# A change to a kernel

A Trainium2 kernel in raw Bass. Each change is traced through the code before it is run; then its result is given, and at the end why.

## The inputs

From the reference program:

~~~python
D_MODEL = 1024
BATCH = 1
SEQ = 512
DEPTH = 2
N_MIXERS = 2
N_CONV = (DEPTH + 1) // 2
N_ATTN = DEPTH // 2
CONV_WIDTH = 31
N_HEADS = 16
HEAD_DIM = D_MODEL // N_HEADS
BLOCK_Q = 128
PEER_HEADS = 8
PEER_DQ = 256
PEER_DQH = PEER_DQ // 2
N_KEYS = 128
N_EXPERTS = N_KEYS * N_KEYS
PEER_TOPK = 16
PEER_CHUNK = 128
ADA_CHUNKS = 6
EPS = 1e-6
kernel_name = 'hybrid_conv_stickbreak_peer_adaln'
_drawn_inputs = setup_inputs
def setup_inputs(seed: int = 0) -> dict:
    key = jax.random.key(seed)
    ks = jax.random.split(key, 24)
    D = D_MODEL
    n = jax.random.normal
    f = jnp.float32
    inv = D ** -0.5
    return {
        'x': n(ks[0], (BATCH, SEQ, D), f),
        'c': n(ks[1], (BATCH, D), f),
        'ada_w': n(ks[2], (DEPTH, D, ADA_CHUNKS * D), f) * (0.5 * inv),
        'ada_b': n(ks[3], (DEPTH, ADA_CHUNKS * D), f) * 0.01,
        'norm_mix_g': 1.0 + 0.02 * n(ks[4], (DEPTH, D), f),
        'norm_ffn_g': 1.0 + 0.02 * n(ks[5], (DEPTH, D), f),
        'cv_w_in': n(ks[6], (N_CONV, D, 2 * D), f) * inv,
        'cv_b_in': n(ks[7], (N_CONV, 2 * D), f) * 0.01,
        'cv_w_dw': n(ks[8], (N_CONV, CONV_WIDTH, D), f) * CONV_WIDTH ** -0.5,
        'cv_b_dw': n(ks[9], (N_CONV, D), f) * 0.01,
        'cv_ln_g': 1.0 + 0.02 * n(ks[10], (N_CONV, D), f),
        'cv_ln_b': n(ks[11], (N_CONV, D), f) * 0.01,
        'cv_w_out': n(ks[12], (N_CONV, D, D), f) * inv,
        'cv_b_out': n(ks[13], (N_CONV, D), f) * 0.01,
        'sb_w_qkv': n(ks[14], (N_ATTN, D, 3 * N_HEADS * HEAD_DIM), f) * inv,
        'sb_w_o': n(ks[15], (N_ATTN, N_HEADS * HEAD_DIM, D), f) * (N_HEADS * HEAD_DIM) ** -0.5,
        'pk_w_q': n(ks[16], (DEPTH, D, PEER_HEADS * PEER_DQ), f) * inv,
        'pk_keys': n(ks[17], (DEPTH, PEER_HEADS, 2, N_KEYS, PEER_DQH), f) * PEER_DQH ** -0.5,
        'pk_u': n(ks[18], (DEPTH, N_EXPERTS, D), f) * inv,
        'pk_v': n(ks[19], (DEPTH, N_EXPERTS, D), f),
        'final_g': 1.0 + 0.02 * n(ks[20], (D,), f),
    }
def setup_inputs(seed=0):
    import zlib
    import numpy as np
    out = dict(_drawn_inputs(seed))
    spreads = {}
    factors = {'norm_mix_g': 2.736,
     'cv_b_in': 4.221,
     'cv_b_dw': 3.205,
     'cv_ln_g': 2.922,
     'cv_ln_b': 4.126,
     'cv_b_out': 3.014,
     'final_g': 2.939}
    for name, (base, spread) in spreads.items():
        noise = np.random.default_rng([zlib.crc32(name.encode()), seed]).standard_normal(out[name].shape)
        drawn = base * np.exp(spread * noise) if base else spread * noise
        out[name] = __import__('jax').numpy.asarray(drawn.astype(out[name].dtype))
    for name, factor in factors.items():
        out[name] = (out[name] * factor).astype(out[name].dtype)
    return out
~~~

## The kernel

This version passes the check below. Parts that the changes do not touch are left out, as marked.

~~~python
from contextlib import ExitStack, contextmanager
import concourse.bass as bass
from concourse import mybir
F32 = mybir.dt.float32
I32 = mybir.dt.int32
U32 = mybir.dt.uint32
ALU = mybir.AluOpType
ACT = mybir.ActivationFunctionType
AX = mybir.AxisListType
P = 128
D = 1024
SEQ = 512
DEPTH = 2
KB = D // P
TILES = SEQ // P
HALF = 2 * P
WIDTH = 31
HEADS = 16
HD = D // HEADS
PAIRS = HEADS // 2
PH = 8
# ... lines 22 to 44 left out
for _name, _n in (("c", KB), ("g_mix", DEPTH * KB), ("g_ffn", DEPTH * KB), ("b_in", 2 * KB), ("w_dw", KB * WIDTH),
                  ("b_dw", KB), ("ln_g", KB), ("ln_b", KB)):
# ... lines 47 to 49 left out
ADA_CHUNKS = 6 * D // NC
STRIP = 32
STRIPS = P // STRIP
# ... lines 53 to 68 stand in the diff
SH1, SC1, G1, SH2, SC2, G2 = range(0, ADA_CHUNKS, D // NC)
class Steps:
    def __init__(self, engine, sem, met):
        self.engine, self.sem, self.met, self.count, self.static = engine, sem, met, 0, 0
    def apart(self):
        self.engine.sem_inc(self.met, 1)
# ... lines 75 to 84 left out
    def free(self, instruction):
        instruction.then_inc(self.sem, 1)
        self.count = self.count + 1
        self.static += 1
    def settle(self):
        self.engine.wait_ge(self.sem, self.count)
# ... lines 91 to 99 left out
def build(nc, a, out):
    with ExitStack() as ctx:
# ... lines 102 to 109 left out
        g1_row, sh2_row, sc2_row = (mod_rows[:, i * D:(i + 1) * D] for i in range(3))
# ... lines 111 to 114 left out
        h_rows = sb("h_rows", [P, 2, D])
# ... lines 116 to 124 left out
        ident = sb("ident", [P, P])
# ... lines 126 to 134 left out
        rstd = sb("rstd", [P, 2, 2])
# ... lines 136 to 153 left out
        xn = scratch[:, 0:D]
# ... lines 155 to 180 left out
        c_ts = [region[:, 4336 + i * 2048:6384 + i * 2048].rearrange("p (k t) -> p k t", k=KB) for i in range(2)]
        ln_rstd = region[:, 8432:8688]
        b_out_row = region[0:1, 8704:9728]
# ... lines 184 to 192 left out
        mid = [ps("mid0"), ps("mid1")]
# ... lines 194 to 200 left out
        def col(name, i=None, n=1):
            at, size = COLS[name]
            return cols[:, at:at + size] if i is None else cols[:, i + at:i + at + n]
# ... lines 204 to 213 left out
        acc_full, acc_free, ada_used = sem("acc_full"), sem("acc_free"), sem("ada_used")
# ... lines 215 to 217 left out
        root_ready, rstd_ready, xn_ready, xn_t_full, h_t_ready, h_rows_ready = map(
            sem, ("root_ready", "rstd_ready", "xn_ready", "xn_t_full", "h_t_ready", "h_rows_ready"))
        conv_ready, mean_full, centred, squared, var_full, dev_ready, normed, silu_ready = map(
            sem, ("conv_ready", "mean_full", "centred", "squared", "var_full", "dev_ready", "normed", "silu_ready"))
        scores_full, scores_ready = map(sem, ("scores_full", "scores_ready"))
        found, looked_up, best_ready, exp_ready, picks_ready = map(
            sem, ("found", "looked_up", "best_ready", "exp_ready", "picks_ready"))
# ... lines 225 to 241 left out
        CREDIT = 2
# ... lines 243 to 245 left out
        def free(stage, l, h, i):
            return CREDIT + NUMBER[stage, l, h, i] + 1
        def half_no(l, h):
# ... lines 249 to 254 stand in the diff
        block = ctx.enter_context(nc.Block())
        def dense_no(l, g, i=0):
            return (l * ROUNDS + g) * ROUND + i
        @block.sync
        def _(sp):
            sp.dma_start(cols[:, :], a["cols"]).then_inc(cols_in, 16)
            src = {("ada", 0): a["ada0"], ("ada", 1): a["ada1"], ("glu", 0): a["w_in"], ("out", 0): a["w_out"],
                   ("pk", 0): a["pk0"], ("qkv", 1): a["w_qkv"], ("out", 1): a["w_o"], ("pk", 1): a["pk1"]}
# ... lines 263 to 275 left out
            def load_late():
                for n in range(LATE):
# ... lines 278 to 281 left out
                    sp.dma_start(weights[:, n % 2, :], a["ada1"][ADA_CHUNKS - LATE + n, :, :]).then_inc(late_in[n % 2], 16)
            def tables(l):
# ... lines 284 to 288 left out
                for s in range(2):
                    if l == 0:
                        sp.wait_ge(late_used, LATE - 1 + s)
# ... lines 292 to 314 left out
            for n in range(len(CHAIN)):
# ... lines 316 to 319 left out
                if at == ("glu", 0, 0, 1):
                    sp.dma_start(sub_keys, a["keys0"]).then_inc(keys_in, 16)
                    sp.dma_start(b_out_row, a["b_out"].rearrange("(o n) -> o n", o=1)).then_inc(b_out_in, 16)
# ... lines 323 to 343 left out
        def _(pool):
# ... lines 345 to 360 left out
            pool.sem_inc(u_used, U_CREDIT)
            pool.sem_inc(v_used, V_CREDIT)
# ... lines 363 to 387 left out
            def look_up(l, h, head):
                number = PK[l, h] + head
                tt_op, ts_op, copy = nc.gpsimd.tensor_tensor, nc.gpsimd.tensor_scalar, nc.gpsimd.tensor_copy
                chosen = chosen_of[h]
                here = slice(head * TOPK, (head + 1) * TOPK)
                pool.wait_ge(found, number + 1)
# ... lines 394 to 409 left out
                pool.wait_ge(looked_up, number + 1)
            for q in range(2 * DEPTH):
                if q % 2 == 0:
# ... lines 413 to 416 left out
                    pool.wait_ge(scores_full, PK[l, 1] + 8)
# ... lines 418 to 426 left out
        def _(pe):
            pe.sem_inc(acc_free, CREDIT)
            pe.sem_inc(scores_ready, CREDIT)
            pe.sem_inc(gates_ready, CREDIT)
            pe.sem_inc(gates_full, CREDIT)
            pe.wait_ge(consts_ready, 1)
            def chunk_in(stage, l, h, i):
                n, m = NUMBER[stage, l, h, i], NUMBER[stage, l, h, i]
                pe.wait_ge(weights_in[n % 2], 16 * (n // 2 + 1))
                pe.wait_ge(acc_free, m + 1)
                return weights[:, n % 2, :], acc[m % 2]
            def by_token(stage, l, h, i, lhs, bias=None):
                w, to = chunk_in(stage, l, h, i)
                for tt in range(2):
                    if bias is not None:
                        nc.tensor.matmul(to[:, tt * NC:(tt + 1) * NC], ones_row[0:1, :], bias[0:1, i * NC:(i + 1) * NC],
                                         start=True, stop=False)
                    for k in range(KB):
                        last = nc.tensor.matmul(to[:, tt * NC:(tt + 1) * NC], lhs(k, tt), w[:, k * NC:(k + 1) * NC],
                                                start=k == 0 and bias is None, stop=k == KB - 1)
                last.then_inc(acc_full, 1)
            def by_channel(stage, l, h, i):
                w, to = chunk_in(stage, l, h, i)
                for c in range(2):
                    for k in range(KB):
# ... lines 452 to 467 stand in the diff
            def ada_chunk(n, chunk, to, first):
                window = STRIP - 1 - n
                for k in range(KB):
# ... lines 471 to 475 left out
            def beside(stage, l, h, i):
                for layer, n in BESIDE.get((stage, l, h, i), ()):
                    at = OF_ADA[layer, n]
                    pe.wait_ge(ada_in[at % 2], 16 * (at // 2 + 1))
                    ada_chunk(n, ada_slots[at % 2], out_e[1 - layer], n == (0 if layer else NOW)).then_inc(ada_used, 1)
            def ada_bias_in(part, to):
                pe.wait_ge(bias_in, 32 if part == 2 else 16)
                nc.tensor.matmul(to[:, 0:NC], ident[0:ADA_CHUNKS, :], ada_bias[:, :], start=False, stop=True
# ... lines 484 to 503 left out
            def means(h, pairs):
                for i in pairs:
                    pe.wait_ge(conv_ready, h * (KB // 2) + i + 1)
                    for k in (2 * i, 2 * i + 1):
                        last = nc.tensor.matmul(mean, ones_mean[:, :], c_ts[h][:, k, :], start=k == 0, stop=k == KB - 1)
                if i == KB // 2 - 1:
                    last.then_inc(mean_full, 1)
            def variance(h):
                for k in range(KB):
                    if k % (KB // 2) == 0:
                        pe.wait_ge(squared, 2 * h + k // (KB // 2) + 1)
                    last = nc.tensor.matmul(var, ones_mean[:, :], c_sq[:, k, :], start=k == 0, stop=k == KB - 1)
# ... lines 516 to 525 stand in the diff
                pe.wait_ge(scores_ready, n + 1)
                for tt in range(2):
                    for c in range(2):
                        at = tt * 2 * NK + c * NK
# ... lines 530 to 546 stand in the diff
                else:
                    by_token("qkv", 1, h, 8 + j, lambda k, tt: columns_of[h][:, k, tt * P:(tt + 1) * P])
            def first_attention():
                def logits(pair):
                    if pair % 2 == 0:
                        pe.wait_ge(acc_free, free("qkv", 1, 0, 4 + pair // 2))
                    if pair:
                        pe.wait_ge(sigs_ready, 4 * pair)
                    for tt in range(2):
                        n = (tt + 1) * P
                        for e in range(2):
                            rows = slice(e * HD, (e + 1) * HD)
                            nc.tensor.matmul(out_e[2 * e][:, tt * P:tt * P + n], q_t[rows, pair, tt * P:(tt + 1) * P],
                                             keys_t[rows, pair, 0:n], start=True, stop=True, tile_position=(e * HD, 0)
# ... lines 561 to 571 left out
                def pair_out(pair):
                    if pair % 2 == 0:
                        pe.wait_ge(acc_free, free("qkv", 1, 0, 8 + pair // 2))
# ... lines 575 to 595 left out
            def second_attention():
                pe.wait_ge(acc_free, free("qkv", 1, 1, QKV[-1]))
                def logits(pair):
                    if pair:
                        pe.wait_ge(sigs_ready, UNITS + 4 * pair)
                    for tt in range(2):
                        for e in range(2):
                            rows = slice(e * HD, (e + 1) * HD)
# ... lines 604 to 641 left out
            def peer(l):
                pe.wait_ge(scores_ready, PK[l, 1] + PH + CREDIT)
                pe.wait_ge(looked_up, PK[l, 0] + PH)
# ... lines 645 to 695 left out
                pe.wait_ge(gates_ready, (l * ROUNDS + 1) * GROUPS + CREDIT)
# ... lines 697 to 716 left out
            spread_columns(0, mid[0])
            norm(0, 0, 0)
            normed_columns(0, 0, 0)
            for i in range(8):
                if i == 6:
                    norm(0, 1, 0)
                by_channel("glu", 0, 0, i)
                beside("glu", 0, 0, i)
            ada_bias_in(1, out_e[1])
            normed_columns(0, 1, 0)
            for i in range(8):
                by_channel("glu", 0, 1, i)
                beside("glu", 0, 1, i)
                if i == 1:
                    spread_columns(1, mid[1])
                if 2 <= i < 6:
# ... lines 733 to 751 stand in the diff
            ada_bias_in(2, out_e[0])
            spread_columns(2, acc[1])
            peer(0)
            norm(1, 1, 0)
            normed_columns(1, 1, 0)
            project(1, 0, 1)
            norm(1, 0, 0)
            project(1, 0, 2)
            normed_columns(1, 0, 0)
            for kind in range(3):
                project(0, 0, kind)
            spread_rows(1, range(8), out_e)
            first_attention()
# ... lines 765 to 770 stand in the diff
                        project(1, j, kind)
            second_attention()
# ... lines 773 to 778 stand in the diff
            steps = Steps(act, act_steps, None)
            act.wait_ge(consts_ready, 1)
            act.wait_ge(cols_in, 16)
            nc.scalar.activation(c_act[:, :], col("c"), ACT.Silu).then_inc(c_silu_ready, 1)
            def roots(h, t, ready=lambda tt: None):
                for tt in range(2):
# ... lines 785 to 792 stand in the diff
                elif l == 0:
                    act.wait_ge(x_in, 16)
# ... lines 795 to 808 stand in the diff
                            k = 4 * g + j
                            last = nc.scalar.activation(columns_of[h][:, k, tt * P:(tt + 1) * P], mid[g][:, j * P:(j + 1) * P],
                                                        ACT.Identity, scale=mod_cols[:, 2 * which + 1, k:k + 1],
                                                        bias=mod_cols[:, 2 * which, k:k + 1])
                    last.then_inc(h_t_ready, 1)
            def spread_rows(l, halves, banks):
                rows = [g1_row, sh2_row, sc2_row, g2_row]
                for i in halves:
                    act.wait_ge(rows_full, 8 * l + i + 1)
                    nc.scalar.activation(rows[i // 2][:, i % 2 * 512:(i % 2 + 1) * 512], banks[i % len(banks)][:, :], ACT.Copy
                                         ).then_inc(rows_ready, 1)
            def glu(h, i):
                m = NUMBER["glu", 0, h, i]
                act.wait_ge(acc_full, full("glu", 0, h, i))
                nc.scalar.activation(c_ts[h][:, i, :], acc[m % 2][:, HALF:2 * HALF], ACT.Sigmoid, bias=col("b_in", KB + i))
                nc.scalar.activation(u_t[:, i, PAST + h * HALF:PAST + (h + 1) * HALF], acc[m % 2][:, 0:HALF], ACT.Identity,
                                     bias=col("b_in", i)).then_inc(acc_free, 1)
            def square_dev(h):
                for n, blocks in enumerate(quarters):
                    act.wait_ge(centred, 2 * h + n + 1)
                    nc.scalar.activation(c_sq[:, blocks, :], c_ts[h][:, blocks, :], ACT.Square).then_inc(squared, 1)
            def deviation(h):
# ... lines 831 to 841 stand in the diff
                act.wait_ge(acc_full, full("qkv", 1, h, i))
                two = acc[m % 2][:, :].rearrange("p (c t) -> p c t", c=2)
                to = (q_t[:, 2 * j:2 * j + 2, :], keys_t[:, 2 * j:2 * j + 2, h * HALF:(h + 1) * HALF],
                      values[:, 2 * h:2 * h + 2, j * NC:(j + 1) * NC])[kind]
                nc.scalar.activation(to, two, ACT.Copy).then_inc(acc_free, 1)
            def first_attention():
                def sigmoids(pair):
                    for e in range(2):
                        for tt in range(2):
                            n = (tt + 1) * P
                            act.wait_ge(z_full, 4 * pair + 3 + e)
                            for to, sign in ((stay_of, -1), (beta_of, 1)):
                                last = nc.scalar.activation(to[pair % 2][:, e, tt, 0:n], out_e[2 * e][:, tt * P:tt * P + n], ACT.Sigmoid,
                                                            scale=sign * HD ** -0.5)
# ... lines 856 to 864 left out
                def pair_out(pair):
                    act.wait_ge(o_full, pair + 1)
                    nc.scalar.activation(q_t[:, pair, :], mid[pair % 2][:, 0:HALF], ACT.Copy).then_inc(o_ready, 1)
# ... lines 868 to 877 left out
            def second_attention():
                def sigmoids(pair):
                    for e in range(2):
                        for tt in range(2):
                            n = keys_seen(tt)
                            act.wait_ge(z_full, UNITS + 4 * pair + 2 * tt + e + 1)
                            for to, sign in ((stay_of, -1), (beta_of, 1)):
                                last = nc.scalar.activation(to[pair % 2][:, e, tt, 0:n], out_e[2 * e + tt][:, 0:n], ACT.Sigmoid,
                                                            scale=sign * HD ** -0.5)
# ... lines 887 to 895 left out
                def pair_out(pair):
                    act.wait_ge(o_full, PAIRS + pair + 1)
                    nc.scalar.activation(q_t[:, pair, :], mid[0][:, 0:HALF], ACT.Copy).then_inc(o_ready, 1)
                act.wait_ge(looked_up, PK[1, 0] + PH)
# ... lines 900 to 907 left out
            def take_q(l, h, i):
                act.wait_ge(acc_full, full("pk", l, h, i))
                nc.scalar.activation(qs[:, i % 2, :], acc[NUMBER["pk", l, h, i] % 2][:, :], ACT.Copy).then_inc(acc_free, 1)
            def take_scores(l, h, i):
# ... lines 912 to 925 stand in the diff
                    act.wait_ge(best_ready, j + 1)
                    nc.scalar.activation(pick_gate[:, h, tt, :], pick_gate[:, h, tt, :], ACT.Exp).then_inc(exp_ready, 1)
# ... lines 928 to 931 left out
            def peer(l):
                act.wait_ge(picks_t_full, l + 1)
                act.wait_ge(h_rows_ready, 2 * l + 2)
                nc.scalar.activation(pick_t[:, 0:2, :].rearrange("p m t -> p (m t)"), mid[0][:, :], ACT.Copy)
                nc.scalar.activation(pick_t[:, 2, :], mid[1][:, 0:HALF], ACT.Copy).then_inc(picks_t_ready, 1)
                exps(l, 1)
                def take_gates(g, i, s):
                    act.wait_ge(gates_full, i * 2 + ((l * ROUNDS + g) * GROUPS + s + 1 + CREDIT))
                    if g == 0:
                        for c, bank in enumerate(first_banks[s]):
# ... lines 942 to 954 left out
                for g in range(ROUNDS):
                    q = 2 * l + g
                    def blocks(b):
# ... lines 958 to 962 left out
                    with act.Fori(0, BATCHES - 1) as b:
                        blocks(b)
                        row_gelu(q, b + 1)
                    blocks(BATCHES - 1)
                    if g == 0:
                        row_gelu(q + 1, 0)
            def ada(part):
                act.wait_ge(ada_full, part + 1)
                nc.scalar.activation(ada_rows[:, :], out_e[part % 2][:, 0:NC], ACT.Copy).then_inc(ada_ready, 1)
# ... lines 972 to 974 left out
            norm(0, 0, 0)
            for i in range(4):
                glu(0, i)
            norm(0, 1, 0)
            for i in range(4, 8):
# ... lines 980 to 999 stand in the diff
            peer(0)
            squares(1, 1, 0)
            norm(1, 1, 0)
            squares(1, 0, 0)
            norm(1, 0, 0)
# ... lines 1005 to 1011 left out
            norm(1, 0, 1)
            select(1, 0)
# ... lines 1014 to 1023 left out
            for t in LAST:
                act.wait_ge(*((x_gather, DEPTH) if t >= 2 else (x_dense, 2 * DEPTH - 1 + t)))
                steps(nc.scalar.activation(xn[:, :], x[:, t, :], ACT.Square, accum_out=sumsq[:, t // 2, t % 2:t % 2 + 1]))
                nc.scalar.activation(root[:, t // 2, t % 2:t % 2 + 1], sumsq[:, t // 2, t % 2:t % 2 + 1], ACT.Sqrt, scale=1.0 / D,
                                     bias=eps_col[:, :]).then_inc(last_root_ready, 1)
        @block.vector
        def _(dve):
            steps = Steps(dve, dve_steps, dve_waits_met)
            tt_op, ts_op = nc.vector.tensor_tensor, nc.vector.tensor_scalar
# ... lines 1033 to 1035 left out
            def reciprocal_root(l, h, which):
                dve.wait_ge(root_ready, norm_no(l, h, which, 0) // 2 + 1)
                nc.vector.reciprocal(rstd[:, h, :], root[:, h, :]).then_inc(rstd_ready, 1)
            def spread_columns(part):
                dve.wait_ge(cols_full, part + 1)
                columns = (mid[0], mid[1], acc[1])[part][:, 0:2 * ADA_CHUNKS].rearrange("p (c m k) -> p m k c", c=2, m=6)
# ... lines 1042 to 1045 left out
                for to, _, g in norms:
                    last = stt_op(out=mod_cols[:, to + 1, :], in0=mod_cols[:, to + 1, :], scalar=1.0,
                                  in1=col(g, part // 2 * KB, KB), op0=ALU.add, op1=ALU.mult)
                last.then_inc(mod_ready, 1)
            def scale_row(l):
                dve.wait_ge(rows_ready, 8 * (l + 1))
                dve.wait_ge(g_ffn_in, 16 * (l + 1))
# ... lines 1053 to 1064 stand in the diff
                            g1_row[:, at].unsqueeze(1).to_broadcast([P, 2, NC]), ALU.mult))
                to = x[:, 2 * h:2 * h + 2, at]
                tt_op(to, to, both, ALU.add).then_inc(acc_free, 1)
                dve.wait_ge(acc_free, free("out", l, h, i))
            def conv(h, i, taps):
                if taps[0] == 0:
                    for k in (2 * i, 2 * i + 1):
                        dve.wait_ge(acc_free, free("glu", 0, h, k))
                    now = u_t[:, 2 * i:2 * i + 2, PAST + h * HALF:PAST + (h + 1) * HALF]
                    steps(tt_op(now, now, c_ts[h][:, 2 * i:2 * i + 2, :], ALU.mult))
                for j in taps:
                    for k in (2 * i, 2 * i + 1):
                        to = c_ts[h][:, k, :]
                        seen = u_t[:, k, h * HALF + j:h * HALF + j + HALF]
                        tap = col("w_dw", k * WIDTH + j)
                        if j == 0:
                            steps.behind(ts_op(to, seen, tap, col("b_dw", k), ALU.mult, ALU.add))
                        else:
                            steps.behind(stt_op(out=to, in0=seen, scalar=tap, in1=to, op0=ALU.mult, op1=ALU.add))
                steps.settle()
                if taps[-1] == WIDTH - 1:
                    dve.sem_inc(conv_ready, 1)
# ... lines 1087 to 1092 left out
            def normalise(h):
                dve.wait_ge(dev_ready, h + 1)
                steps(nc.vector.reciprocal(ln_rstd, ln_rstd))
                for blocks in quarters:
                    tt_op(c_ts[h][:, blocks, :], c_ts[h][:, blocks, :], ln_rstd.unsqueeze(1).to_broadcast(wide), ALU.mult
                          ).then_inc(normed, 1)
            def attention(h):
                def head_weights(head, par, e):
                    keys = [(2 * h + tt + 1) * P for tt in range(2)]
                    stay, beta = stay_of[par], beta_of[par]
                    for tt, n in enumerate(keys):
                        dve.wait_ge(sigs_ready, head * 2 + (h * UNITS + tt + 1))
# ... lines 1105 to 1111 left out
                    for tt, n in enumerate(keys):
                        if tt:
                            steps.settle()
                        tt_op(beta[:, e, tt, 0:n - 1], beta[:, e, tt, 0:n - 1], stay[:, e, tt, 1:n], ALU.mult).then_inc(a_ready, 1)
# ... lines 1116 to 1119 left out
            def split_places():
                steps.behind(ts_op(sixteenth[:, :, :], best_i[:, :, :], 4, None, ALU.logical_shift_right))
                steps.behind(ts_op(quarter[:, :, :], best_i[:, :, :], 2, None, ALU.logical_shift_right))
                steps.behind(ts_op(low_bits[:, :, :], best_i[:, :, :], float(MANY * TOPK), float(TOPK - FEW), ALU.is_lt, ALU.mult))
# ... lines 1124 to 1128 left out
            def choose(h, number):
                if number:
                    dve.wait_ge(looked_up, number)
# ... lines 1132 to 1138 stand in the diff
                cand = [r[:, 0:CAND] for r in sums]
                max_, max_index, replace = nc.vector.max, nc.vector.max_index, nc.vector.match_replace
                eights = [slice(head * TOPK + 8 * i, head * TOPK + 8 * i + 8) for i in range(2)]
# ... lines 1142 to 1145 left out
                def list_(tt, c):
                    at = head * (2 * NK) + c * NK
                    return scores[h][:, tt, at:at + NK]
                def sums_of(rows, n, at):
                    both_sums = rank_room[h][:, 2 * NK:4 * NK].rearrange("p (t n) -> p t n", t=2)[:, :, at:at + len(rows) * n]
                    steps.behind(tt_op(both_sums.rearrange("p t (i k) -> p t i k", k=n),
                                       top[:, :, 0, rows[0]:rows[-1] + 1].unsqueeze(3).to_broadcast([P, 2, len(rows), n]),
                                       top[:, :, 1, 0:n].unsqueeze(2).to_broadcast([P, 2, len(rows), n]), ALU.add))
# ... lines 1154 to 1177 stand in the diff
                both_apart(lambda tt: replace(out=left[tt], in_to_replace=pick_gate[:, h, tt, eights[0]], in_values=cand[tt],
                                              imm_value=LOWEST))
                both_apart(lambda tt: max_(pick_gate[:, h, tt, eights[1]], left[tt]))
                both_apart(lambda tt: max_index(best_i[:, tt, 8:16], pick_gate[:, h, tt, eights[1]], left[tt]))
            def less_best(l, h):
                steps.settle()
                split_places()
                steps.settle()
                join_places()
                steps.settle()
                choose(h, PK[l, h] + PH - 1)
                steps.settle()
                dve.sem_inc(found, 1)
                for tt in range(2):
                    gates = pick_gate[:, h, tt, :].rearrange("p (h k) -> p h k", h=PH)
# ... lines 1193 to 1207 left out
            def dots_done(q, b):
                dve.wait_ge(u_used, (b + q * BATCHES) * BATCH + (BATCH + U_CREDIT))
                dve.sem_inc(dots_ready, 1)
            def weigh(q, b):
                dve.wait_ge(gelu_ready, b + (q * BATCHES + 1))
                at = bass.ds(b * BATCH, BATCH)
                tt_op(acts[:, at], acts[:, at], pick_gate[:, 1, q % 2, at], ALU.mult).then_inc(acts_ready, 1)
                dve.wait_ge(acts_ready, b + (q * BATCHES + 1))
            def v_add(q, b, r):
# ... lines 1217 to 1219 left out
                stt_op(out=y[:, :], in0=v_rows[:, r % VR, :], scalar=acts[:, bass.ds(b * BATCH + r, 1)], in1=y[:, :],
                       op0=ALU.mult, op1=ALU.add).then_inc(v_used, 1)
# ... lines 1222 to 1225 left out
            def peer(l):
# ... lines 1227 to 1238 left out
                dve.wait_ge(h_rows_ready, 2 * l + 2)
# ... lines 1240 to 1248 left out
                for g in range(ROUNDS):
                    q = 2 * l + g
                    steps(nc.vector.memset(y[:, :], 0.0))
                    dve.wait_ge(gates_ready, (l * ROUNDS + g + 1) * GROUPS + CREDIT)
                    def four(b, after):
                        weigh(q, b)
                        for n in range(PER_BATCH):
# ... lines 1256 to 1262 left out
                            tt_op(e_now, e_now, gate, ALU.mult).then_inc(e_act_ready, 1)
# ... lines 1264 to 1275 left out
                    dve.wait_ge(gates_full, (l + 1) * ROUNDS * GROUPS + CREDIT)
                    for c in range(2):
                        add_gather(g, c)
                dve.sem_inc(x_gather, 1)
            def add_dense(l, tt):
                dve.wait_ge(vtab_used, (l + 1) * NK)
                for c in range(2):
                    steps.behind(tt_op(y_tmps[:, c, :], out_e[2 * tt + c][:, :], g2_row[:, c * 512:(c + 1) * 512], ALU.mult))
                for c in range(2):
                    half = slice(c * 512, (c + 1) * 512)
                    steps.behind(tt_op(x[:, tt, half], x[:, tt, half], y_tmps[:, c, :], ALU.add))
                steps.settle()
                dve.sem_inc(x_dense, 1)
# ... lines 1289 to 1291 left out
            nc.vector.tensor_reduce(strips[:, :], ident[:, :].rearrange("p (j m) -> p m j", j=STRIPS), axis=AX.X, op=ALU.add
                                    ).then_inc(strips_ready, 1)
            reciprocal_root(0, 0, 0)
# ... lines 1295 to 1337 stand in the diff
            spread_columns(2)
            peer(0)
            add_dense(0, 0)
# ... lines 1341 to 1345 left out
            for i in range(4):
                residual(1, 0, i)
            reciprocal_root(1, 0, 1)
            for head in range(PH):
                rank(1, 0, head)
            less_best(1, 0)
            softmax(1, 0)
            attention(1)
# ... lines 1354 to 1363 stand in the diff
            add_dense(1, 1)
            dve.wait_ge(final_in, 16)
            for n, t in enumerate(LAST):
                dve.wait_ge(last_root_ready, n + 1)
                steps(nc.vector.reciprocal(rstd[:, t // 2, t % 2:t % 2 + 1], root[:, t // 2, t % 2:t % 2 + 1]))
                stt_op(out=x[:, t, :], in0=x[:, t, :], scalar=rstd[:, t // 2, t % 2:t % 2 + 1], in1=final_row, op0=ALU.mult,
                       op1=ALU.mult).then_inc(out_ready, 1)
def kernel(**inputs):
# ... lines 1372 to 1375 left out
    def chunked(w):
        n = w.shape[1]
        return np.ascontiguousarray(w.reshape(KB, P, n // NC, NC).transpose(2, 1, 0, 3)).reshape(n // NC, P, CHUNK)
# ... lines 1379 to 1406 left out
~~~

## The check

Each version is built for the chip and then run in the instruction-level simulator with its race detector on. The run must end, and the outputs must be finite and agree with the reference within bounds. A version can fail by a data race, a semaphore race, a deadlock, NaN or inf, wrong values, a read of memory that it has not written, or a refusal by the build. The simulator fills memory that was never written with NaN and refuses most reads of bytes that still belong to an earlier tile.

## Change 1, to the kernel above

~~~diff
--- before.py
+++ after.py
@@ -53,16 +53,18 @@
 NOW = 8
 QKV = [kind * 4 + j for j in range(4) for kind in range(3)]
 AHEAD = (4, 8)
+FIRST = 6
 CHAIN = ([("glu", 0, h, i) for h in range(2) for i in range(8)] +
-         [(c, 0, h, i) for h in range(2) for c, k in (("out", 4), ("pk", 8)) for i in range(k)] +
+         [(c, 0, h, i) for c, h, k in (("out", 0, range(4)), ("pk", 0, range(FIRST)), ("out", 1, range(4)),
+                                       ("pk", 0, range(FIRST, 8)), ("pk", 1, range(8))) for i in k] +
          [("qkv", 1, 1, i) for i in AHEAD] +
          [(c, 1, h, i) for h in range(2) for c, k in (("qkv", QKV), ("out", range(4)), ("pk", range(8)))
           for i in k if not (c == "qkv" and h and i in AHEAD)])
 NUMBER = {_c: _n for _n, _c in enumerate(CHAIN)}
-LATE = 8
+LATE = 12
 BESIDE = ({("glu", 0, 0, _i): [(0, NOW + 2 * _i), (0, NOW + 2 * _i + 1)] for _i in range(8)} |
-          {("out", 0, 0, _i): [(1, _i)] for _i in range(3)} | {("out", 0, 0, 3): [(1, _i) for _i in range(3, 8)]} |
-          {("pk", 0, 0, 4 + _i): [(1, 8 + _i)] for _i in range(4)} | {("out", 0, 1, 3): [(1, 12 + _i) for _i in range(4)]})
+          {("out", 0, 0, _i): [(1, _i)] for _i in range(3)} | {("out", 0, 0, 3): [(1, 3), (1, 4)]} |
+          {("pk", 0, 0, _i): [(1, 5 + _i)] for _i in range(FIRST)} | {("pk", 0, 0, 6): [(1, 11)]})
 AHEAD_AT = NUMBER["qkv", 1, 1, AHEAD[0]]
 ADA = [_a for _c in CHAIN for _a in BESIDE.get(_c, ())]
 OF_ADA = {_a: _n for _n, _a in enumerate(ADA)}
@@ -249,6 +251,8 @@
             return 2 * l + h
         def norm_no(l, h, which, tt):
             return ((l * 2 + which) * 2 + (1 - h if l and not which else h)) * 2 + tt
+        def normed_rows(h, which, tt):
+            return h_rows[:, tt, :] if which and h else xn
         N_NORMS = 4 * 2 * DEPTH
         PK = {(l, h): half_no(l, h) * 8 for l in range(DEPTH) for h in range(2)}
         quarters = [slice(0, KB // 2), slice(KB // 2, KB)]
@@ -452,16 +456,19 @@
                         last = nc.tensor.matmul(to[:, c * HALF:(c + 1) * HALF], w[:, k * NC + c * P:k * NC + (c + 1) * P],
                                                 columns_of[h][:, k, :], start=k == 0, stop=k == KB - 1)
                 last.then_inc(acc_full, 1)
-            def norm(l, h, which):
+            def norm(l, h, which, between=None):
                 for tt in range(2):
                     n = norm_no(l, h, which, tt)
+                    if tt and between:
+                        between()
                     pe.wait_ge(xn_ready, n + 1)
                     if n:
                         pe.wait_ge(h_t_ready, n)
+                    rows = normed_rows(h, which, tt)
                     for g in range(2):
                         for j in range(4):
                             k = 4 * g + j
-                            last = nc.tensor.transpose(mid[g][:, j * P:(j + 1) * P], xn[:, k * P:(k + 1) * P], ident[:, :])
+                            last = nc.tensor.transpose(mid[g][:, j * P:(j + 1) * P], rows[:, k * P:(k + 1) * P], ident[:, :])
                         last.then_inc(xn_t_full, 1)
             def normed_columns(l, h, which):
                 pe.wait_ge(h_t_ready, norm_no(l, h, which, 1) + 1)
@@ -516,10 +523,14 @@
                 last.then_inc(var_full, 1)
             def conv_out(h, i):
                 if i == 0:
-                    pe.wait_ge(silu_ready, h + 1)
+                    pe.wait_ge(silu_ready, 2 * h + 1)
                     if h == 0:
                         pe.wait_ge(b_out_in, 16)
-                by_token("out", 0, h, i, lambda k, tt: c_ts[h][:, k, tt * P:(tt + 1) * P], b_out_row)
+                def lhs(k, tt):
+                    if (i, tt, k) == (0, 0, KB // 2):
+                        pe.wait_ge(silu_ready, 2 * h + 2)
+                    return c_ts[h][:, k, tt * P:(tt + 1) * P]
+                by_token("out", 0, h, i, lhs, b_out_row)
             def score(l, h, i):
                 n = i + PK[l, h]
                 pe.wait_ge(acc_free, free("pk", l, h, i))
@@ -530,17 +541,21 @@
                         last = nc.tensor.matmul(mid[i % 2][:, at:at + NK], qs[:, i % 2, c * HALF + tt * P:c * HALF + (tt + 1) * P],
                                                 sub_keys[:, i * (2 * NK) + c * NK:i * (2 * NK) + (c + 1) * NK], start=True, stop=True)
                 last.then_inc(scores_full, 1)
-            def select(l, h, between={}):
+            def select(l, h, heads=range(PH), between={}):
                 normed_columns(l, h, 1)
                 pe.wait_ge(keys_in, 16 * (l + 1))
-                for i in range(PH):
+                for i in heads:
                     by_channel("pk", l, h, i)
                     beside("pk", l, h, i)
-                    if i:
-                        score(l, h, i - 1)
+                    if i != 1:
+                        score(l, h, max(i - 1, 0))
                     if i in between:
                         between[i]()
-                score(l, h, PH - 1)
+            def last_query():
+                by_channel("pk", 0, 0, PH - 1)
+                pe.wait_ge(h_t_ready, norm_no(0, 1, 1, 0) + 1)
+                score(0, 0, PH - 2)
+                pe.wait_ge(scores_ready, PK[0, 0] + PH - 1 + CREDIT)
             def project(h, j, kind):
                 if kind < 2:
                     by_channel("qkv", 1, h, kind * 4 + j)
@@ -733,19 +748,24 @@
                     spread_rows(0, (2 * i - 4, 2 * i - 3), out_e[2:4])
                 if i == 4:
                     means(0, range(4))
-                if i == 6:
+                if i == 5:
                     pe.wait_ge(rows_ready, 8)
                     variance(0)
             for i in range(4):
                 conv_out(0, i)
                 beside("out", 0, 0, i)
             norm(0, 0, 1)
-            select(0, 0, {4: lambda: means(1, range(4)), 6: lambda: variance(1)})
+            select(0, 0, range(FIRST), {1: lambda: means(1, range(3)), 2: lambda: means(1, (3,)), 4: lambda: variance(1)})
             for i in range(4):
                 conv_out(1, i)
-                beside("out", 0, 1, i)
-            norm(0, 1, 1)
+                if i == 0:
+                    score(0, 0, FIRST - 1)
+            by_channel("pk", 0, 0, FIRST)
+            beside("pk", 0, 0, FIRST)
+            norm(0, 1, 1, last_query)
+            score(0, 0, PH - 1)
             select(0, 1)
+            score(0, 1, PH - 1)
             for n in range(LATE):
                 pe.wait_ge(late_in[n % 2], 16 * (n // 2 + 1))
                 ada_chunk(ADA_CHUNKS - LATE + n, weights[:, n % 2, :], out_e[0], False).then_inc(late_used, 1)
@@ -765,6 +785,7 @@
             attention_out(0)
             norm(1, 0, 1)
             select(1, 0)
+            score(1, 0, PH - 1)
             for j in range(4):
                 for kind in range(3):
                     if kind * 4 + j not in AHEAD:
@@ -773,6 +794,7 @@
             attention_out(1)
             norm(1, 1, 1)
             select(1, 1)
+            score(1, 1, PH - 1)
             peer(1)
         @block.scalar
         def _(act):
@@ -785,8 +807,8 @@
                     ready(tt)
                     steps(nc.scalar.activation(xn[:, :], x[:, t + tt, :], ACT.Square, accum_out=sumsq[:, h, tt:tt + 1]))
                 nc.scalar.activation(root[:, h, :], sumsq[:, h, :], ACT.Sqrt, scale=1.0 / D, bias=eps_col[:, :]).then_inc(root_ready, 1)
-            def scaled(h, tt):
-                nc.scalar.activation(xn[:, :], x[:, 2 * h + tt, :], ACT.Copy, scale=rstd[:, h, tt:tt + 1]).then_inc(xn_ready, 1)
+            def scaled(h, which, tt):
+                nc.scalar.activation(normed_rows(h, which, tt), x[:, 2 * h + tt, :], ACT.Copy, scale=rstd[:, h, tt:tt + 1]).then_inc(xn_ready, 1)
             def squares(l, h, which):
                 if which:
                     act.wait_ge(acc_free, free("out", l, h, 3))
@@ -795,14 +817,14 @@
                 elif h:
                     act.wait_ge(x_gather, l)
                 roots(h, 2 * h, (lambda tt: act.wait_ge(x_dense, 2 * l - 1 + tt)) if l and not (which or h) else lambda tt: None)
-            def norm(l, h, which):
+            def norm(l, h, which, between=None):
                 act.wait_ge(mod_ready, 3 if l else 1 + which)
                 act.wait_ge(rstd_ready, norm_no(l, h, which, 0) // 2 + 1)
                 for tt in range(2):
                     n = norm_no(l, h, which, tt)
-                    if which and h and tt:
-                        act.wait_ge(h_rows_ready, 2 * l + 1)
-                    scaled(h, tt)
+                    scaled(h, which, tt)
+                    if tt and between:
+                        between()
                     for g in range(2):
                         act.wait_ge(xn_t_full, 2 * n + g + 1)
                         for j in range(4):
@@ -831,11 +853,12 @@
                 act.wait_ge(var_full, h + 1)
                 nc.scalar.activation(ln_rstd, var, ACT.Sqrt, bias=eps_col[:, :]).then_inc(dev_ready, 1)
             def silu(h):
-                for k in range(KB):
-                    if k % (KB // 2) == 0:
-                        act.wait_ge(normed, 2 * h + k // (KB // 2) + 1)
-                    last = nc.scalar.activation(c_ts[h][:, k, :], c_ts[h][:, k, :], ACT.Silu, scale=col("ln_g", k), bias=col("ln_b", k))
-                last.then_inc(silu_ready, 1)
+                for n, blocks in enumerate(quarters):
+                    act.wait_ge(normed, 2 * h + n + 1)
+                    for k in range(blocks.start, blocks.stop):
+                        last = nc.scalar.activation(c_ts[h][:, k, :], c_ts[h][:, k, :], ACT.Silu, scale=col("ln_g", k),
+                                                    bias=col("ln_b", k))
+                    last.then_inc(silu_ready, 1)
             def take(h, j, kind):
                 i = kind * 4 + j
                 m = NUMBER["qkv", 1, h, i]
@@ -912,14 +935,18 @@
                 act.wait_ge(scores_full, PK[l, h] + i + 1)
                 nc.scalar.activation(scores[h][:, :, i * (2 * NK):(i + 1) * (2 * NK)],
                                      mid[i % 2][:, :].rearrange("p (t n) -> p t n", t=2), ACT.Copy).then_inc(scores_ready, 1)
-            def select(l, h, between={}):
-                for i in range(PH):
+            def select(l, h, heads=range(PH), between={}):
+                for i in heads:
                     take_q(l, h, i)
-                    if i:
-                        take_scores(l, h, i - 1)
+                    if i != 1:
+                        take_scores(l, h, max(i - 1, 0))
                     if i in between:
                         between[i]()
-                take_scores(l, h, PH - 1)
+                take_scores(l, h, heads[-1])
+            def last_query():
+                take_q(0, 0, PH - 2)
+                take_q(0, 0, PH - 1)
+                take_scores(0, 0, PH - 2)
             def exps(l, h):
                 for tt in range(2):
                     j = 2 * half_no(l, h) + tt
@@ -980,20 +1007,21 @@
                 glu(0, i)
             ada(1)
             for i in range(8):
+                if i == 5:
+                    square_dev(0)
+                if i == 7:
+                    silu(0)
                 glu(1, i)
                 if 2 <= i < 6:
                     spread_rows(0, (2 * i - 4, 2 * i - 3), out_e[2:4])
                 if i == 5:
-                    square_dev(0)
-                if i == 6:
                     deviation(0)
-            silu(0)
             squares(0, 0, 1)
             norm(0, 0, 1)
-            select(0, 0, {5: lambda: square_dev(1), 6: lambda: deviation(1)})
-            silu(1)
+            select(0, 0, range(FIRST), {3: lambda: square_dev(1), 4: lambda: (deviation(1), silu(1))})
             squares(0, 1, 1)
-            norm(0, 1, 1)
+            norm(0, 1, 1, last_query)
+            take_scores(0, 0, PH - 1)
             select(0, 1)
             exps(0, 0)
             ada(2)
@@ -1053,12 +1081,13 @@
                 stt_op(out=sc2_row, in0=sc2_row, scalar=1.0, in1=g_ffn_row, op0=ALU.add, op1=ALU.mult).then_inc(rows_done, 1)
                 dve.wait_ge(rows_done, l + 1)
             def gather_rows(l, tt):
-                dve.wait_ge(xn_ready, norm_no(l, 1, 1, tt) + 1)
-                steps(tt_op(h_rows[:, tt, :], xn[:, :], sc2_row, ALU.mult))
+                dve.wait_ge(xn_t_full, 2 * norm_no(l, 1, 1, tt) + 2)
+                steps(tt_op(h_rows[:, tt, :], h_rows[:, tt, :], sc2_row, ALU.mult))
                 tt_op(h_rows[:, tt, :], h_rows[:, tt, :], sh2_row, ALU.add).then_inc(h_rows_ready, 1)
             def residual(l, h, i):
                 m = NUMBER["out", l, h, i]
                 dve.wait_ge(acc_full, full("out", l, h, i))
+                dve.wait_ge(acc_free, free("out", l, h, i) - 1)
                 at = slice(i * NC, (i + 1) * NC)
                 both = y_tmp[:, :].rearrange("p (t n) -> p t n", t=2)
                 steps(tt_op(both, acc[m % 2][:, :].rearrange("p (t n) -> p t n", t=2),
@@ -1132,7 +1161,8 @@
                 steps.behind(tt_op(chosen_of[h], place_i[:, :, :, :].rearrange("p t c i -> p (t c i)").unsqueeze(1)
                                    .to_broadcast([P, TOPK, 4 * TOPK]), iota16[:, :].unsqueeze(2).to_broadcast([P, TOPK, 4 * TOPK]),
                                    ALU.is_equal))
-            def rank(l, h, head):
+            def rank(l, h, head, between=None):
+                mark = 0 if head == PH - 1 else 1
                 number = PK[l, h] + head
                 now_i = top_i[:, number % 3]
                 rest, sums = ([rank_room[h][:, (2 * i + tt) * NK:(2 * i + tt + 1) * NK] for tt in range(2)] for i in range(2))
@@ -1154,24 +1184,28 @@
                 dve.wait_ge(scores_ready, number + 1 + CREDIT)
                 for c in range(2):
                     both_apart(lambda tt: max_(top[:, tt, c, 0:8], list_(tt, c)))
-                    if head and c == 0:
+                    if head and c == mark:
                         split_places()
                     both_apart(lambda tt: max_index(now_i[:, tt, c, 0:8], top[:, tt, c, 0:8], list_(tt, c)))
-                    if head and c == 0:
+                    if head and c == mark:
                         join_places()
                     both_apart(lambda tt: replace(out=rest[tt], in_to_replace=top[:, tt, c, 0:8],
                                                   in_values=list_(tt, c), imm_value=LOWEST))
-                    if head and c == 0:
+                    if head and c == 0 == mark:
                         choose(h, number - 1)
                     both_apart(lambda tt: max_(top[:, tt, c, 8:16], rest[tt]))
-                    if c == 0:
-                        if head:
-                            dve.sem_inc(found, 1)
-                    else:
+                    if c == 1:
                         steps.settle()
                         sums_of(range(MANY), TOPK, 0)
                         sums_of(range(MANY, TOPK), FEW, MANY * TOPK)
+                        if head and mark:
+                            choose(h, number - 1)
                     both_apart(lambda tt: max_index(now_i[:, tt, c, 8:16], top[:, tt, c, 8:16], rest[tt]))
+                    if head and c == mark:
+                        dve.sem_inc(found, 1)
+                    if c == 0 and between:
+                        steps.settle()
+                        between()
                 left = [r[:, 0:CAND] for r in rest]
                 both_apart(lambda tt: max_(pick_gate[:, h, tt, eights[0]], cand[tt]))
                 both_apart(lambda tt: max_index(best_i[:, tt, 0:8], pick_gate[:, h, tt, eights[0]], cand[tt]))
@@ -1295,43 +1329,48 @@
             reciprocal_root(0, 1, 0)
             steps(nc.vector.memset(u_t[:, :, 0:PAST], 0.0))
             spread_columns(0)
-            every, early, late = range(WIDTH), range(0, 8), range(8, WIDTH)
+            every = range(WIDTH)
             conv(0, 0, every)
             conv(0, 1, every)
             conv(0, 2, every)
             conv(0, 3, every)
             spread_columns(1)
-            conv(1, 0, early)
+            conv(1, 0, range(0, 15))
             centre(0)
-            conv(1, 0, late)
+            conv(1, 0, range(15, WIDTH))
             normalise(0)
-            for i in range(4):
-                conv(1, 1, range(8 * i, min(8 * i + 8, WIDTH)))
-                residual(0, 0, i)
-            conv(1, 2, early)
+            conv(1, 1, range(0, 20))
+            residual(0, 0, 0)
+            conv(1, 1, range(20, WIDTH))
+            residual(0, 0, 1)
+            conv(1, 2, range(0, 10))
+            residual(0, 0, 2)
+            conv(1, 2, range(10, 20))
+            residual(0, 0, 3)
+            conv(1, 2, range(20, 25))
             reciprocal_root(0, 0, 1)
-            conv(1, 2, late)
+            conv(1, 2, range(25, WIDTH))
             scale_row(0)
             conv(1, 3, every)
+            rank(0, 0, 0)
             centre(1)
-            rank(0, 0, 0)
             rank(0, 0, 1)
+            rank(0, 0, 2)
             normalise(1)
-            rank(0, 0, 2)
             rank(0, 0, 3)
-            residual(0, 1, 0)
-            rank(0, 0, 4)
-            for i in range(1, 4):
-                residual(0, 1, i)
-            rank(0, 0, 5)
+            rank(0, 0, 4, lambda: residual(0, 1, 0))
+            rank(0, 0, 5, lambda: residual(0, 1, 1))
+            residual(0, 1, 2)
+            residual(0, 1, 3)
             reciprocal_root(0, 1, 1)
             rank(0, 0, 6)
-            gather_rows(0, 0)
-            gather_rows(0, 1)
             rank(0, 0, 7)
             less_best(0, 0)
             for head in range(PH):
                 rank(0, 1, head)
+                if head == 2:
+                    for tt in range(2):
+                        gather_rows(0, tt)
                 if head == 6:
                     softmax(0, 0)
             less_best(0, 1)
@@ -1354,10 +1393,11 @@
             for i in range(4):
                 residual(1, 1, i)
             reciprocal_root(1, 1, 1)
-            gather_rows(1, 0)
-            gather_rows(1, 1)
             for head in range(PH):
                 rank(1, 1, head)
+                if head == 2:
+                    for tt in range(2):
+                        gather_rows(1, tt)
             less_best(1, 1)
             peer(1)
             add_dense(1, 0)
~~~

### Trace

1. The hunks in order.
 - Constants: CHAIN puts pk(0,0,6..7) after out(0,1,*); LATE goes 8 to 12; BESIDE places ada chunks (1,0..11).
 - `normed_rows`: returns `h_rows[:, tt, :]` instead of `xn` for which=1, h=1.
 - PE `norm`: gains a `between` and transposes `rows` into mid[0], mid[1].
 - PE `conv_out`: `silu_ready` is counted twice per half.
 - PE `select`: takes `heads`, scores head 0 at once, and no longer scores the last head; `last_query` is new.
 - PE main: variance(0) moves to i=5; score(0,0,5), pk(0,0,6), `norm(0, 1, 1, last_query)` and `score(0, 0, PH - 1)` are placed by hand; trailing scores are added elsewhere.
 - ACT: `scaled`, `norm`, `silu`, `select`, `last_query` and the main order change; a wait on `h_rows_ready` is removed.
 - DVE: `gather_rows` works in place, `residual` waits for one more `acc_free`, `rank` gets `mark` and `between`, and the main order changes.

2. Chain numbers. glu is 0..15, out(0,0) 16..19, pk(0,0,0..5) 20..25, out(0,1) 26..29, pk(0,0,6) 30, pk(0,0,7) 31, pk(0,1) 32..39. PE issues by_channel and conv_out in exactly that order. PK comes from `half_no(l, h) * 8`, so score numbers are unaffected. Ada coverage: 5 beside out, 6 beside pk 0..5 and 1 beside pk 6 make 12, and LATE adds 12, which gives 24 = 6*1024/256. The SP lines that fetch them are partly left out.

3. Can ACT's and DVE's increments of `acc_free` overtake each other? Chunk 16 is freed by DVE, and the new `dve.wait_ge(acc_free, free("out", l, h, i) - 1)` asks for 2+16 = 18, so glu 15 is freed first. For chunk 26 the wait is 28, after pk 25. ACT frees chunk 30 only inside last_query, behind squares(0,1,1), which waits `free("out", 0, 1, 3)` = 32. The count is ordered at each handover.

4. ACT's early silu(0): does it deadlock? square_dev(0) before glu(1,5) needs centre(0). That needs means(0), which PE issues at i=4 behind chunk 12, which needs chunk 10 freed. Centre(0) follows conv(1,0,0..14), which needs glu(1,0) and glu(1,1) only. Deviation(0) follows ACT's rows 6 and 7, which give PE's `rows_ready` 8. silu(0) at i=7 needs normalise(0), which DVE runs before conv(1,1). No cycle is found.

5. Half silu. ACT increments `silu_ready` twice per half. PE waits 2h+1 at i=0 and 2h+2 on reaching k=4 of the first tile. All later reads follow on PE. Closed.

6. Half 1's middle. means(1) at i=1 and i=2 needs conv_ready 5..8, and conv(1,3) precedes rank(0,0,0). square_dev(1) at i=3 needs centre(1), after rank(0,0,0), which needs score 0; that is now issued at i=0. deviation(1) at i=4 needs variance(1) at i=4 on PE. silu(1) needs normalise(1), after rank 2, and score 2 is issued at i=3. ACT's take_scores(0,0,5) needs score 5, which PE issues after conv_out(1,0), with silu(1) already done. This runs.

7. qs slots in the new select. take_q(2) overwrites qs[0] after take_scores(0) has seen score 0 done; take_q(3) follows take_scores(1). For the split, take_q(6) follows take_scores(4), and take_q(7) follows take_scores(5). Closed.

8. h_rows in place. ACT writes h_rows[:, tt], PE transposes it, and DVE waits `xn_t_full` at 2*6+2 = 14 for tt=0 and 16 for tt=1 before overwriting; in layer 1 it waits 30 and 32. That count is raised on PE alone, by the last transpose of each bank. The removed `h_rows_ready` wait protected xn, which DVE no longer reads. Closed.

9. The mid banks around `norm(0, 1, 1, last_query)`. For tt=0, n=6: transposes fill mid[0] and mid[1], and ACT copies both out and raises h_t_ready to 7. In last_query PE issues chunk 31, waits h_t_ready 7, and score(0,0,6) writes mid[0] after ACT's copy. It then waits scores_ready 0+7+2 = 9, so score 6 has been copied out before the tt=1 transposes reuse mid[0]. That entry is guarded on both sides.

10. The exit: is score(0,0,7) guarded too? After tt=1 (n=7), the transposes g=0 and g=1 fill mid[0] and mid[1] and raise xn_t_full to 15 and 16. norm ends there with no wait. The next PE call is `score(0, 0, PH - 1)`, which writes `mid[i % 2]` = mid[1], all four 128-column blocks (512 columns).
 Its waits are `pe.wait_ge(acc_free, free("pk", l, h, i))` = 2+31+1 = 34 and `pe.wait_ge(scores_ready, n + 1)` = 8. scores_ready is already 9 from last_query.
 acc_free 34 comes from ACT's take_q(0,0,7).

11. Where is that take_q on ACT? In ACT's norm, at tt=1, `between()` runs after `scaled` and before the loop `for g in range(2)`. So take_q(6), take_q(7) and take_scores(6) all precede `act.wait_ge(xn_t_full, 2 * n + g + 1)` and the four copies out of `mid[g][:, j * P:(j + 1) * P]`. Both of score 7's counts are thus met before ACT has begun reading the tt=1 transposes.
 The completion ACT would signal is h_t_ready 8. PE first waits for 8 in `normed_columns(l, h, 1)`, inside select(0,1), which stands after score 7.

12. Does anything else hold score 7 back? `acc_full` plays no part in it; keys_in 16 was long since met; qs[1] was filled by take_q(7). PE's program order keeps score 7 after the transposes, but nothing keeps it after ACT's reads of mid[1]. ACT handles four copies of mid[0] first, then mid[1], while PE goes straight on. The Trainium skill's PSUM page says a TensorE write and a ScalarE read on the same bank and quadrant at once raise a collision, and that the hardware does not arbitrate.
 Even without the simultaneous cycle, the matmul may overwrite columns k=4..7 before they reach columns_of[1].

13. The other trailing scores: score(0,1,7), score(1,0,7) and score(1,1,7) follow their own select, where normed_columns came first, and the mid banks cycle by scores_ready. score(0,0,5) after conv_out(1,0) writes mid[1] with score 3 taken (scores_ready 6). These are sound.

14. Rank: for heads 1 to 6, split, join and choose move to c=1, before best_i is rewritten; `found` still rises once per head, and head 7 keeps the old position. No fault is found there.

15. Weighing. The remaining risk is in unseen SP lines. The clear fault is mid[1]: PE's score(0,0,7) write against ACT's copy of the last transposes, unordered on every schedule, in the first layer. The forecast is a data race there, reported by the detector before any output comparison.

Verdict before the run: it fails with a data race (chance of passing: 5 in 100).

### Result

The version failed with a data race.

~~~text
PsumBankConflict: PSUM bank conflict (core 0): Activation READ(mid1) and the earlier PE WRITE(mid1) both use PSUM bank 7, partitions 0-31, and nothing orders them: the earlier instruction is PE instruction #966 and engine Activation is only synchronized with PE instructions through #962.
Prior Instruction I-4082 :  PE Matmult out=[dt.float32@mid1_set+384:[[512, 128], [1, 128]]] in=[dt.float32@u_rows_set+1920:[[8192, 128], [1, 128]], dt.float32@scratch_set+1920:[[3072, 128], [1, 128]]] start_tensor_calc=True stop_tensor_calc=True tile_size=(128, 128) tile_position=(0, 0)  update:S[scores_full]++1
Current Instruction I-6747 : ACT Activation wait:S[xn_t_full]>=16 out=[dt.float32@u_rows_set+7296:[[8192, 128], [1, 128]]] in=[dt.float32@mid1_set:[[512, 128], [1, 128]], dt.float32@mod_cols_set+20:[[32, 128], [1, 1]], dt.float32@mod_cols_set+28:[[32, 128], [1, 1]], 0] func=ActivationFunctionType.Identity 
~~~

## Trying a fix

Steps 10 to 12 found it: PE #966 is the last block (+384) of `score(0, 0, PH - 1)`; the Activation waiting on xn_t_full 16 reads mid1 for k=4. PE must wait for h_t_ready 8 before that score; the other printed trailing scores already follow normed_columns.

~~~diff
--- before.py
+++ after.py
@@ -764,4 +764,5 @@
             beside("pk", 0, 0, FIRST)
             norm(0, 1, 1, last_query)
+            normed_columns(0, 1, 1)
             score(0, 0, PH - 1)
             select(0, 1)
~~~

`normed_columns(0, 1, 1)` waits for norm_no 7 plus 1, so h_t_ready 8, raised by ACT's last copy out of mid[1]. ACT reaches it on transposes PE has already issued and needs score 7 only afterwards, so no cycle arises. The later wait in select(0, 1) stays harmless. What remains is a second fault hidden behind this one, perhaps in the late weight loads on unprinted lines. Chance of passing: 82 in 100.

The patched version passed the check.

The pass confirms that waiting for `h_t_ready` 8 closes the reported conflict and that the check finds no further fault behind it; the patched version was not run on a chip. It cures the fault without excess order, since that count rises with the last copy out of `mid[1]`. Given up is only the overlap of score 7 with ACT's copies of the last transposes. The wait that opens `select(0, 1)` is now already met; no other printed place needs mending.

## Why change 1 failed

A quadrant of a PSUM bank that another engine reads may be written again only after a count that follows the read, raised by the reader or by an engine that has waited for it. Here that is `h_t_ready`; the score's `acc_free` 34 is raised by work slipped in before the reads, and its `scores_ready` 8 earlier still, by `take_scores(0, 0, 5)`. The rule rests on the message and the PSUM page, by which such a write and read at once raise a collision and the read can return wrong data. Before the change, each half's eight scores stood inside `select`, behind its opening `normed_columns(l, h, 1)`.

The trace in hindsight. The forecast before the first run was right, and steps 10 to 12 decided it. Recounted: `free("pk", 0, 0, 7)` = 2+31+1 = 34, `scores_ready` = 7+2 = 9 in `last_query` (score 7 itself asks for 8), and `xn_t_full` = 2·7+2 = 16.

The pass of the patched version, which adds one line, shows that the order of `acc_free`, the early `silu(0)`, the in-place `h_rows` and the rank order (steps 3, 4, 8, 14) raise no fault in the simulator. The SP fetches of step 2 rested partly on left-out lines. Step 14 left out that head 7's `found` moves too: it now rises after the second `max_index` of c = 0 instead of before it, and nothing here turned on that.

To carry over. When work is slipped between filling a PSUM bank and the other engine's copy out of it, check that the next writer of that bank waits for a count that can be reached only after the copy, the copy's own or a later one; counts which the slipped-in work already raises do not serve.
